# A change to a kernel

A Trainium2 kernel in raw Bass. Each change is traced through the code before it is run; then its result is given, and at the end why.

## The inputs

From the reference program:

~~~python
D_MODEL = 1024
BATCH = 1
SEQ = 512
DEPTH = 1
HEAD_DIM = 64
DIL_GROUPS = ((128, 1), (512, 4), (2048, 16))
DIL_HEADS_PER_GROUP = 4
N_DIL_HEADS = DIL_HEADS_PER_GROUP * len(DIL_GROUPS)
N_SB_HEADS = 8
DIL_WIDTH = N_DIL_HEADS * HEAD_DIM
DIL_OUT_WIDTH = DIL_HEADS_PER_GROUP * HEAD_DIM
SB_WIDTH = N_SB_HEADS * HEAD_DIM
D_FF = 4 * D_MODEL
BLOCK = 128
RMS_EPS = 1e-6
NEG_INF = -1e30
IN_COLS = 3 * DIL_WIDTH + 3 * SB_WIDTH + 2 * D_MODEL
SPLITS = (DIL_WIDTH, 2 * DIL_WIDTH, 3 * DIL_WIDTH,
          3 * DIL_WIDTH + SB_WIDTH, 3 * DIL_WIDTH + 2 * SB_WIDTH, 3 * DIL_WIDTH + 3 * SB_WIDTH,
          3 * DIL_WIDTH + 3 * SB_WIDTH + D_MODEL)
CHUNK = 64
N_META = 16
EPS = 1e-6
POOL_WIDTH = 512
POOL_GROUPS = 4
POOL_GROUP_DIM = POOL_WIDTH // POOL_GROUPS
POOL_WINDOWS = (2, 4, 8, 16)
GLA_HEADS = 4
GLA_DK = 64
GLA_DV = 128
GLA_KEY = GLA_HEADS * GLA_DK
GLA_VAL = GLA_HEADS * GLA_DV
GLA_GATE_RANK = 16
GLA_TAU = 16.0
D_FF_2 = 4 * D_MODEL
def setup_inputs(seed=0):
    out = dict(first_inputs(seed))
    for name, value in second_inputs(seed + 1).items():
        if name != "x":
            out[name + "_2"] = value
    return out
def setup_inputs(seed=0):
    import zlib
    import numpy as np
    out = dict(_drawn_inputs(seed))
    spreads = {}
    factors = {'norm_mix_g': 4.122,
     'b_gate': 8.0,
     'b_gate_2': 3.797,
     'gla_norm_2': 4.107,
     'norm_mlp_g': 4.287}
    for name, (base, spread) in spreads.items():
        noise = np.random.default_rng([zlib.crc32(name.encode()), seed]).standard_normal(out[name].shape)
        drawn = base * np.exp(spread * noise) if base else spread * noise
        out[name] = __import__('jax').numpy.asarray(drawn.astype(out[name].dtype))
    for name, factor in factors.items():
        out[name] = (out[name] * factor).astype(out[name].dtype)
    return out
~~~

## The kernel

This version passes the check below. Parts that the changes do not touch are left out, as marked.

~~~python
from contextlib import ExitStack
import concourse.bass as bass
from concourse import mybir
F32 = mybir.dt.float32
F32R = mybir.dt.float32r
I32 = mybir.dt.int32
BF16 = mybir.dt.bfloat16
U32 = mybir.dt.uint32
ALU = mybir.AluOpType
ACT = mybir.ActivationFunctionType
AX_X = mybir.AxisListType.X
P = 128
DM = 1024
KT = DM // P
S1 = 512
META = 16
S2 = META + S1
ONE, ALL, REAL = 1, 2, 3
HALF2 = S2 // 2
DH = 64
# ... lines 21 to 24 left out
EPS = 1.0e-6
# ... lines 26 to 29 left out
CH, NCH = 64, 9
PADL = NCH * CH
# ... lines 32 to 34 left out
LEVELS = (64, 32, 16, 8, 4, 2)
WINDOWS = (2, 4, 8, 16)
G_MLP, G_FIN, G_MIX2, G_FFN2, G_FIN2, B_GATE, B_GATE2, POOL_SC, GLA_G, G_MIX, NVEC = (
# ... lines 38 to 40 left out
T2_K, T2_LR, T2_Q, T2_A, T2_V, T2_R, T2_PM, T2_GY = (
    T2, T2 + 2, T2 + 3, T2 + 5, T2 + 9, T2 + 13, T2 + 17, T2 + 18)
T2_GB = T2_GY + 16
T2_GO = T2_GB + 8
# ... lines 45 to 49 left out
N2_POOL, N2_PM, N2_O, N2_M, N2_FFN = N2_MIX + 8, N2_MIX + 12, N2_MIX + 16, N2_MIX + 20, N2_MIX + 28
N2_HID = N2_FFN + 8
def staged(n):
    return n + 1 - sum(KT for n0 in (N_MIX, N_MLP, N2_MIX, N2_FFN) if n0 < n)
def make_loads():
    loads, t = [], 0
    def add(name, at, kt, slabs):
# ... lines 57 to 59 left out
    def wide(name, base, tiles, kt=KT):
# ... lines 61 to 97 left out
def make_between():
    between = {t: [] for t in range(T2, T2_MLP)}
    between[T2_LR + 1] += [("gate_up",)]
    between[T2_LR + 2] += [("decay",)]
    for g in range(4):
        between[T2_A + g + 2] += [("pool_split", g)]
        between[T2_V + g + 1] += [("v_rows", g)]
    units = 2 * (len(LEVELS) + 3)
    t = T2_A
    for y in range(units + 2):
        if y < units:
            between[t] += [("unit_d", y)]
        if 0 <= y - 1 < units:
            between[t] += [("unit_qk", y - 1)]
        if 0 <= y - 2 < units:
            between[t] += [("unit_mm", y - 2)]
        t += 1
        if t == T2_PM:
            t += 1
# ... lines 117 to 131 stand in the diff
    between = make_between()
    slab = {}
    for p, (_, _, kt, n, t) in enumerate(loads):
        for i in range(n):
            slab[t + i] = (p, i, kt, n)
    def weight_view(name, at, kt, cols):
        if name == "pool_mix":
            return d["w_pool_mix_2"][0].rearrange("g c e -> c g e")
        if name in ("mlp_out", "mlp_out_2"):
            c, i = at
# ... lines 142 to 148 left out
    with ctx:
        def sb(name, shape, dt=F32):
            return ctx.enter_context(nc.sbuf_tensor(name, shape, dt))
        def sem(name):
            return ctx.enter_context(nc.semaphore(name))
        X = sb("X", [P, KT, S2])
# ... lines 155 to 159 left out
        SQ = sb("SQ", [P, 2, META + S2])
        SS, RS = sb("SS", [P, S2]), sb("RS", [P, S2])
        ident, ones = sb("ident", [P, P]), sb("ones", [P, P])
        vecT = sb("vecT", [P, NVEC])
        halfb = sb("halfb", [P, 16])
        wgu = sb("wgu", [32, 256])
        stat = sb("stat", [P, 5, 16])
        ebe = sb("ebe", [P, 2, NCH])
        masks = sb("masks", [P, 6, CH])
# ... lines 169 to 171 left out
        ps = ctx.enter_context(nc.psum_tensor("ps", [P, 8, 512], F32))
        def region(at, *shape):
            n = 1
            for s in shape:
                n *= s
            assert at + n <= AR, (at, shape)
            v = arena[:, at:at + n]
            if len(shape) == 2:
                v = v.rearrange("p (a b) -> p a b", a=shape[0])
            return v
# ... lines 182 to 206 left out
        k2, q2 = region(0, 2, PADL), region(1152, 2, S1)
        bS = region(2176, 2, PADL)
        la = region(3328, 2, PADL)
        Kn = region(3328, 2, CH * 8)
        GB2 = region(0, 8, S1)
# ... lines 212 to 231 stand in the diff
        msq = region(10264, KT, META)
        RS1 = region(4480, S1)
        wsum = SQ
        Y = region(0, 8, S1)
        ON = region(4096, 4, DM)
# ... lines 237 to 239 left out
        r_tok = stat[:, 4, 0:4]
        params_in, gain_in = sem("params_in"), sem("gain_in")
        x_in = [sem(f"x_in{i}") for i in range(4)]
        w_landed = [sem("w_landed0"), sem("w_landed1")]
        w_first, xt_copied_act = sem("w_first"), sem("xt_copied_act")
        x_summed, x_diag = sem("x_summed"), sem("x_diag")
        hi_ready, lo_ready = sem("hi_ready"), sem("lo_ready")
        slab_done, evac_done = sem("slab_done"), sem("evac_done")
        f_ready, hi_split, act_ready = sem("f_ready"), sem("hi_split"), sem("act_ready")
        sq_ready, ss_done = sem("sq_ready"), sem("ss_done")
        stat_done, ms_ready, sqrt_ready, rstd_ready = (
            sem("stat_done"), sem("ms_ready"), sem("sqrt_ready"), sem("rstd_ready"))
        consts_ready, pool_step = sem("consts_ready"), sem("pool_step")
        di_ready, dist_step = sem("di_ready"), sem("dist_step")
        bias_ready = sem("bias_ready")
        gain_psum, gain_ready, late_scaled = sem("gain_psum"), sem("gain_ready"), sem("late_scaled")
        vec_psum, vec_ready, halfb_ready = sem("vec_psum"), sem("vec_ready"), sem("halfb_ready")
        xt_psum, xt_copied, meta_psum, meta_copied = (
            sem("xt_psum"), sem("xt_copied"), sem("meta_psum"), sem("meta_copied"))
        vtrans_done, vnat_copied = sem("vtrans_done"), sem("vnat_copied")
        gate_done = sem("gate_done")
        scores_done, logits_done, max_done, negmax_ready, probs_ready = (
            sem("scores_done"), sem("logits_done"), sem("max_done"), sem("negmax_ready"), sem("probs_ready"))
        pt_psum, pt_copied, pv_done, rden_done, o_norm = (
            sem("pt_psum"), sem("pt_copied"), sem("pv_done"), sem("rden_done"), sem("o_norm"))
        oT_psum, oa_hi, oa_ready = sem("oT_psum"), sem("oa_hi"), sem("oa_ready")
        sb_scores, sb_rest, sb_take, sb_scan, sb_probs = (
            sem("sb_scores"), sem("sb_rest"), sem("sb_take"), sem("sb_scan"), sem("sb_probs"))
        restart_ready, futureb_ready = sem("restart_ready"), sem("futureb_ready")
        sb_pt_psum, sb_pt_copied, sb_pv = sem("sb_pt_psum"), sem("sb_pt_copied"), sem("sb_pv")
        ob_hi, ob_ready = sem("ob_hi"), sem("ob_ready")
        gain2_ready, meta_sum, meta_hi, meta_split = (
            sem("gain2_ready"), sem("meta_sum"), sem("meta_hi"), sem("meta_split"))
        sq2_ready, ss2_done, sqrt1_ready, ms1_step = (
            sem("sq2_ready"), sem("ss2_done"), sem("sqrt1_ready"), sem("ms1_step"))
        x_normed = sem("x_normed")
        zeros2_ready = sem("zeros2_ready")
        gu_psum, u_ready, u_abs, u_exp, u_ln, la_ready, bs_ready, ebe_ready = (
            sem("gu_psum"), sem("u_ready"), sem("u_abs"), sem("u_exp"), sem("u_ln"), sem("la_ready"),
            sem("bs_ready"), sem("ebe_ready"))
        vr_psum, vr_copied = sem("vr_psum"), sem("vr_copied")
# ... lines 281 to 289 stand in the diff
            sem("y_ready"), sem("y_psum"), sem("y_copied"), sem("y_low"), sem("y_high"), sem("out_done"))
        def dense_psum(t, kind):
            if kind == ONE:
                return ps[:, t % 2, :]
            bank = 2 * ((t + 1) % 2)
# ... lines 295 to 303 stand in the diff
            return ps[:, bank:bank + 2, :].rearrange("p a b -> p (a b)")
        def width(kind):
            return S2 if kind == ALL else S1
        def raw_half(p_slot, half, kt, n):
            return raw[:, p_slot, 0:kt * n * P].rearrange("p (k n) -> p k n", k=kt)[
                :, :, half * P:(half + 1) * P]
        def raw_slab(t):
            p, half, kt, n = slab[t]
            return raw_half(p % 2, half, kt, n)
        def lr_slab(col):
            return w_slab(wh, T2_LR % 2, KT)[:, :, col:col + 16]
        def w_slab(w, slot, kt):
            return w[:, slot, 0:kt * P].rearrange("p (k n) -> p k n", k=kt)
# ... lines 317 to 334 left out
        def level_ref(y):
            l, j = y // 2, y % 2
            c0 = 1 if l < len(LEVELS) else 0
            b = LEVELS[l] if l < len(LEVELS) else CH
            at = b // 2 - 1 if l < len(LEVELS) else CH - 1
            v = bS[:, j, c0 * CH:(c0 + 8) * CH].rearrange("p (a b) -> p a b", b=b)
            return v, v[:, :, at:at + 1].to_broadcast([P, S1 // b, b]), b
        U_DIAG, U_END, U_START = 2 * len(LEVELS), 2 * len(LEVELS) + 2, 2 * len(LEVELS) + 4
# ... lines 343 to 348 left out
        def _(sp):
            def load_x(i):
                at = slice(i * 256, (i + 1) * 256)
# ... lines 352 to 364 left out
            def load(p):
                name, at, kt, n, t = loads[p]
# ... lines 367 to 371 left out
            def mlp_loads(which, w1, w2):
                t0, _, p0 = MLPS[which]
                with sp.Fori(0, CHUNKS - 1) as c:
                    for i in range(8):
                        sp.wait_ge(lo_ready, t0 + 16 * c + 2 * i - 2)
                        if i < 4:
                            src = w1[:, bass.ds(c * DM + i * 256, 256)]
                        else:
                            src = w2[bass.ds(c * DM, DM), (i - 4) * 256:(i - 3) * 256]
# ... lines 381 to 410 left out
        def _(pool):
# ... lines 412 to 422 left out
            for c in range(4):
                rows = slice(32 * c, 32 * c + 32)
# ... lines 425 to 506 left out
        def _(act):
            def convert(t):
                if t >= T_END:
                    return
                p, half, kt, n = slab[t]
# ... lines 512 to 524 left out
            def square(norm, m, kind):
# ... lines 526 to 528 left out
                src = X[:, m, S2 - width(kind):S2]
# ... lines 530 to 622 left out
            for a in range(4):
                if a >= 1:
                    act.wait_ge(x_summed, a)
                act.activation(SQ[:, :, :].rearrange("p a b -> p (a b)")[:, 0:DM], xnat[:, a, :], ACT.Square,
                               accum_out=stat[:, 4, 4 + a:5 + a]).then_inc(x_summed, 1)
# ... lines 628 to 646 left out
            def dil_exp(u):
# ... lines 648 to 650 left out
                for b in range(2):
                    x = 2 * u + b
                    act.activation(Lg[u % 2][:, b, 0:ncol], Lg[u % 2][:, b, 0:ncol], ACT.Exp,
                                   bias=stat[:, 1, x:x + 1], scale=0.125,
                                   accum_out=stat[:, 2, x:x + 1]).then_inc(probs_ready, 1)
            def dil_copy(u):
# ... lines 657 to 660 left out
                act.activation(PT[:, :, 0:c1 + 2 * P], ps[:, 4:6, 0:c1 + 2 * P], ACT.Copy).then_inc(pt_copied, 1)
            def oa_hi_copy(k):
                act.wait_ge(oT_psum, k + 1)
                act.activation(oa_view(Bh, 3 - k), oT_view, ACT.Copy).then_inc(oa_hi, 1)
# ... lines 665 to 692 left out
            def sb_copy(w):
# ... lines 694 to 697 left out
                act.activation(PTb[:, :, 0:nk], ps[:, 4:6, 0:nk], ACT.Copy).then_inc(sb_pt_copied, 1)
            def ob_hi_copy(k):
                n = 3 - k
                act.wait_ge(sb_pv, 4 * k + 4)
                act.activation(Bh[:, 2:6, n * P:(n + 1) * P],
                               ps[:, ob_bank(n), :].rearrange("p (a b) -> p a b", a=4), ACT.Copy).then_inc(ob_hi, 1)
# ... lines 704 to 721 left out
            act.preload_act_table(ACT.Sqrt)
# ... lines 723 to 725 left out
                feed(1, N_MLP + m, m, G_MLP, ONE, Bh, lambda: act.wait_ge(evac_done, T_OUT + m + 1))
            convert(T_MLP + 1)
            stats(1)
            mlp(ONE)
            def decay_exp():
# ... lines 731 to 737 stand in the diff
                    act.wait_ge(u_abs, j + 1)
                    act.activation(e, e, ACT.Exp, scale=-1.0).then_inc(u_exp, 1)
                    act.wait_ge(u_exp, j + 1)
                    act.activation(e, e, ACT.Ln, bias=1.0).then_inc(u_ln, 1)
                for j in range(2):
                    act.wait_ge(bs_ready, j + 1)
                    act.activation(ebe[:, j, :], bS[:, j, CH - 1:PADL:CH], ACT.Exp, scale=1.0 / TAU)\
                       .then_inc(ebe_ready, 1)
            def job(what):
                kind = what[0]
                if kind == "decay":
# ... lines 749 to 760 stand in the diff
                    if l == U_DIAG // 2:
                        return
                    x = exp_no(y)
                    e = Ed[:, x % 2, :]
                    if y < U_START:
# ... lines 766 to 769 left out
                    else:
                        act.wait_ge(qk_ready, y - 2 + 1)
                        act.activation(e, bS[:, j, CH:], ACT.Exp, scale=1.0 / TAU).then_inc(d_exp, 1)
                elif kind == "unit_mm":
                    y = what[1]
# ... lines 775 to 793 stand in the diff
                    split(n, Ah[:, h, 0:S1], F[:, n % 2, 0:S1])
                elif kind == "pool_split":
                    g = what[1]
                    n = N2_POOL + g
                    split(n, Ah[:, g, 0:S1], F[:, n % 2, 0:S1])
            def evac(t):
# ... lines 800 to 803 left out
                elif T2_R <= t < T2_PM:
# ... lines 805 to 808 left out
                    act.activation(G2[:, i % 2, :], sr[:, i, :], ACT.Tanh, scale=0.5).then_inc(silu_tanh, 1)
# ... lines 810 to 813 left out
                elif T2_GO <= t < T2_OUT:
                    n = N2_M + t - T2_GO
                    if t == T2_GO:
                        act.wait_ge(slab_done, T2_GO)
                    split(n, Bh[:, t - T2_GO, 0:S1], F[:, n % 2, 0:S1])
            for t in range(T2, T2_OUT):
                if t > T2:
                    convert(t + 1)
                if t == T2:
                    act.wait_ge(ms_ready, 3)
                    act.activation(RS[:, :], RS[:, :], ACT.Sqrt).then_inc(sqrt_ready, 1)
                    act.activation(RS1, RS1, ACT.Sqrt).then_inc(sqrt1_ready, 1)
# ... lines 826 to 837 left out
            act.activation(r_tok, r_tok, ACT.Sqrt).then_inc(sqrt_ready, 1)
# ... lines 839 to 844 left out
        def _(dve):
# ... lines 846 to 856 left out
            def split(n, lo, src, hi):
                dve.wait_ge(hi_split, n + 1)
                dve.tensor_tensor(lo, src, hi, ALU.subtract).then_inc(act_ready, 1)
            def add_square(norm, m, kind):
# ... lines 861 to 864 left out
                dve.tensor_tensor(SS[:, 0:w], SS[:, 0:w], SQ[:, f % 2, 0:w], ALU.add).then_inc(ss_done, 1)
# ... lines 866 to 1003 left out
            def qkv_a(t, src):
# ... lines 1005 to 1007 left out
                dst = qa[:, i, :] if i < 6 else ka[:, i - 6, :] if i < 12 else vt[:, i % 2, :]
# ... lines 1009 to 1021 left out
            for t in range(T_QKV_A + 3, T_GATE_A + 1):
                dve.wait_ge(slab_done, t)
                dst, src = qkv_a(t - 1, dense_psum(t - 1, ONE))
# ... lines 1025 to 1123 left out
            for m in range(KT):
# ... lines 1125 to 1131 left out
                dve.tensor_tensor(f, f, GA[:, m, :], ALU.add).then_inc(f_ready, 1)
# ... lines 1133 to 1144 left out
            def first_stats():
                dve.wait_ge(stat_done, 3)
                dve.tensor_scalar(RS1, ps[:, 7, :], 1.0 / DM, EPS, ALU.mult, ALU.add).then_inc(ms1_step, 1)
                dve.wait_ge(ms1_step, 1)
                dve.tensor_scalar(RS[:, META:S2], RS1, EPS, None, ALU.mult).then_inc(ms1_step, 1)
# ... lines 1150 to 1155 left out
                dve.reciprocal(RS[:, :], RS[:, :]).then_inc(rstd_ready, 1)
                dve.wait_ge(rstd_ready, 3)
            def residual(m):
                if m == 0:
                    dve.wait_ge(sqrt1_ready, 1)
                    dve.reciprocal(RS1, RS1).then_inc(ms1_step, 1)
# ... lines 1162 to 1168 left out
            def silu(i):
                dve.wait_ge(silu_tanh, i + 1)
                dve.scalar_tensor_tensor(out=sr[:, i, :], in0=G2[:, i % 2, :], scalar=1.0, in1=sr[:, i, :],
                                         op0=ALU.add, op1=ALU.mult).then_inc(silu_done, 1)
            def evac(t):
# ... lines 1174 to 1177 left out
                elif t < T2_A:
                    dve.wait_ge(slab_done, t + 1)
                    dve.scalar_tensor_tensor(out=q2[:, t - T2_Q, :], in0=dense_psum(t, REAL), scalar=0.125,
                                             in1=RS[:, META:S2], op0=ALU.mult, op1=ALU.mult).then_inc(evac_done, 1)
# ... lines 1182 to 1190 left out
                elif t == T2_PM:
                    dve.wait_ge(slab_done, t + 1)
                    for g in range(4):
                        n = N2_PM + g
                        dve.wait_ge(act_ready, n - 1)
                        dve.tensor_scalar(F[:, n % 2, 0:S1], pool_bank(g), vecT[:, POOL_SC + g:POOL_SC + g + 1], None,
                                          ALU.mult).then_inc(f_ready, 1)
                        if g >= 1:
                            mixed_lo(g - 1)
                    dve.wait_ge(f_ready, staged(N2_PM + 3))
# ... lines 1201 to 1203 left out
                elif t < T2_GB:
                    i = t - T2_GY
                    if i == 0:
                        dve.wait_ge(silu_done, 4)
                    if i % 4 < 2:
                        scaled(t, G2[:, i % 2, :], REAL)
# ... lines 1210 to 1216 stand in the diff
                elif t < T2_OUT:
                    m = t - T2_GO
                    n = N2_M + m
                    f, g = F[:, n % 2, 0:S1], G2[:, m % 2, :]
                    gated(t, 24 + m, GB2[:, m, :], g, REAL)
# ... lines 1222 to 1224 left out
                    dve.tensor_tensor(f, ma[:, m, :], g, ALU.add).then_inc(f_ready, 1)
            def job(what):
                kind = what[0]
                if kind == "gate_up":
                    for j in range(2):
                        dve.wait_ge(gu_psum, j + 1)
                        dve.tensor_scalar(tokens(UU[:, j, :], 2), ps[:, 4 + 2 * j:6 + 2 * j, 0:HALF2],
                                          vecT[:, B_GATE2 + j:B_GATE2 + j + 1], None, ALU.add).then_inc(u_ready, 1)
# ... lines 1233 to 1241 left out
                elif kind == "unit_d":
# ... lines 1243 to 1247 left out
                    if x >= 2:
                        dve.wait_ge(qk_ready, (y - 2 if y < U_DIAG else y - 4) + 1)
                    dve.tensor_tensor(Ed[:, x % 2, :].rearrange("p (a b) -> p a b", b=b), v, ref, ALU.subtract)\
                       .then_inc(d_ready, 1)
                elif kind == "unit_qk":
                    y = what[1]
                    l, j = y // 2, y % 2
                    if l == U_DIAG // 2:
                        dve.sem_inc(qk_ready, 1)
# ... lines 1257 to 1260 left out
                    if y < U_DIAG:
# ... lines 1262 to 1264 left out
                        dve.tensor_tensor(Kp[:, j, :], k2[:, j, CH:], e, ALU.mult).then_inc(qk_ready, 1)
                    elif y < U_START:
                        dve.wait_ge(mm_done, U_DIAG - 2 + j + 1)
                        dve.tensor_tensor(Kp[:, j, :], k2[:, j, 0:8 * CH], e, ALU.mult).then_inc(qk_ready, 1)
                    else:
                        dve.tensor_tensor(Qs[:, j, :], q2[:, j, :], e, ALU.mult).then_inc(qk_ready, 1)
                    dve.wait_ge(qk_ready, y + 1)
                elif kind == "unit_mm":
                    y = what[1]
                    l, j = y // 2, y % 2
# ... lines 1275 to 1289 stand in the diff
                    dve.wait_ge(ebe_ready, 2)
# ... lines 1291 to 1297 stand in the diff
                        else:
                            ins = dve.scalar_tensor_tensor(out=dst, in0=st[:, j, (c - 1) * P:c * P],
                                                           scalar=ebe[:, j, c:c + 1], in1=kv,
# ... lines 1301 to 1331 stand in the diff
                    w = WINDOWS[g]
                    n = N2_POOL + g
                    f = F[:, n % 2, 0:S1]
                    dve.wait_ge(win_done, (g + 1) * (g + 2) // 2)
                    dve.scalar_tensor_tensor(out=f, in0=wsum[:, g % 2, META:S2], scalar=1.0 / w,
                                             in1=apad[:, g % 2, META:], op0=ALU.mult, op1=ALU.subtract)\
                       .then_inc(f_ready, 1)
# ... lines 1339 to 1371 left out
            dve.tensor_scalar(r_tok, ps[:, 7, 0:4], 1.0 / DM, EPS, ALU.mult, ALU.add).then_inc(ms_ready, 1)
            dve.wait_ge(sqrt_ready, 5)
            dve.reciprocal(r_tok, r_tok).then_inc(rstd_ready, 1)
# ... lines 1375 to 1380 left out
        def _(pe):
# ... lines 1382 to 1511 left out
            def dil_scores(u):
# ... lines 1513 to 1515 left out
                for b in range(2):
                    rows = slice(DH * b, DH * b + DH)
                    pe.matmul(ps[:, 2 + b, 0:c1], qa[rows, jp, n * P:(n + 1) * P],
                              ka[rows, jp, (n + 1 - nb) * P:(n + 1) * P], start=True, stop=True)
                for g in (1, 2):
                    i, col = 2 * g + jp, c1 + (g - 1) * w
                    for c in range(4):
                        for b in range(2):
                            rows = slice(DH * b, DH * b + DH)
# ... lines 1525 to 1542 left out
            def dil_pv(u):
# ... lines 1544 to 1549 left out
                for b in range(2):
                    j = 2 * jp + b
                    for i in range(nb):
                        pe.matmul(ps[:, 7, j * DH:(j + 1) * DH], PT[:, b, i * P:(i + 1) * P],
                                  Vna[:, n + 1 - nb + i, j * DH:(j + 1) * DH], start=(i == 0), stop=False,
                                  skip_group_check=True)
                    for g in (1, 2):
                        head, col = 4 * g + j, c1 + (g - 1) * P
                        for c in range(4):
                            mm = pe.matmul(ps[32 * c:32 * c + 32, 7, j * DH:(j + 1) * DH],
                                           PT[0:w, b, col + 32 * c:col + 32 * c + 32],
                                           Vna[0:w, c, head * DH:(head + 1) * DH], start=False, stop=(g == 2),
                                           skip_group_check=True)
# ... lines 1563 to 1592 left out
            def sb_scores_mm(w):
# ... lines 1594 to 1598 left out
                for b in range(2):
                    rows = slice(DH * b, DH * b + DH)
# ... lines 1601 to 1658 left out
            def first_stats():
                pe.wait_ge(ss_done, 16)
                pe.matmul(ps[:, 7, :], ones[:, :], SS[:, 0:S1], start=True, stop=True)
                pe.wait_ge(ss2_done, 8)
                pe.matmul(ps[:, 6, :], ones[:, :], SS2[:, META:S2], start=True, stop=True)
                pe.matmul(ps[:, 5, 0:META], ones[:, :], SS2[:, 0:META], start=True, stop=True).then_inc(stat_done, 1)
            pe.wait_ge(meta_split, 1)
            slab_with_stats(T2, (Bh, Bl), ALL, split_ready(N2_MIX), first_stats)
            def job(what):
                kind = what[0]
                if kind == "gate_up":
                    pe.wait_ge(evac_done, T2_LR + 1)
                    pe.wait_ge(ms_ready, 3)
                    for j in range(2):
                        for half in range(2):
                            mm = pe.matmul(ps[:, 4 + 2 * j + half, 0:HALF2], wgu[:, j * P:(j + 1) * P],
                                           lr[0:32, half * HALF2:(half + 1) * HALF2], start=True, stop=True)
# ... lines 1676 to 1697 stand in the diff
                    l, j = y // 2, y % 2
# ... lines 1699 to 1767 stand in the diff
                        for i, (a, b) in enumerate(((h, Ah), (h, Al), (l, Ah))):
                            mm = pe.matmul(pool_bank(g), a[:, g, :], b[:, g, 0:S1], start=(i == 0), stop=(i == 2))
                    mm.then_inc(slab_done, 1)
                elif T2_GY <= t < T2_GB and (t - T2_GY) % 4 >= 2:
                    full_slab(t, Ah, Al, 4, REAL, split_ready(N2_PM))
                elif T2_GO <= t:
                    full_slab(t, Ah, Al, 0, REAL, split_ready(N2_O))
                elif t == T2_LR:
                    slab_start(t)
                    for k in range(KT):
                        for b in (Bh, Bl):
                            for half in range(2):
                                mm = pe.matmul(dense_psum(t, ALL)[:, half, :], w_slab(wh, t % 2, KT)[:, k, :],
                                               b[:, k, half * HALF2:(half + 1) * HALF2],
# ... lines 1782 to 1816 left out
~~~

## The check

Each version is built for the chip and then run in the instruction-level simulator with its race detector on. The run must end, and the outputs must be finite and agree with the reference within bounds. A version can fail by a data race, a semaphore race, a deadlock, NaN or inf, wrong values, a read of memory that it has not written, or a refusal by the build. The simulator fills memory that was never written with NaN and refuses most reads of bytes that still belong to an earlier tile.

## Change 1, to the kernel above

~~~diff
--- before.py
+++ after.py
@@ -117,15 +117,13 @@
     assert t <= T2_GY + 8
     between[T2_GY + 8] += [("kv", 0)]
     between[T2_GY + 9] += [("kv", 1)]
-    t = T2_GY + 13
     for j in range(2):
-        at = t + 4 * j
-        between[at] += [("o_mm", j, 0)]
-        between[at + 1] += [("o_mm", j, 1)]
-        between[at + 2] += [("o_stat", 2 * j), ("o_stat", 2 * j + 1)]
-        between[at + 3] += [("o_norm", 2 * j)]
-        between[at + 5] += [("o_norm", 2 * j + 1)]
-    assert t + 9 < T2_GO
+        t = T2_GY + 11 + 4 * j
+        between[t] += [("o_mm", j)]
+        between[t + 1] += [("o_sq", j)]
+        between[t + 2] += [("o_scale", j)]
+        between[t + 3] += [("o_norm", 2 * j)]
+        between[t + 5] += [("o_norm", 2 * j + 1)]
     return between
 def build(nc, d):
     loads, first_mlp, second_mlp = make_loads()
@@ -212,20 +210,18 @@
         Ed = region(4480, 2, S1)
         Qp, Kp = region(5504, 2, S1), region(6528, 2, S1)
         st = region(4480, 2, 8 * P)
-        osb = region(6528, 2, S1)
-        osb2 = region(3328, 2, S1)
+        On, osq = region(6528, 2, S1), region(3328, 8, P)
         sc = region(7552, 2, S1)
-        Vn = region(8576, 2, NCH * P)
-        Qs = region(10880, 2, S1)
-        sr = region(11904, 4, S1)
-        apad = region(11904, 2, S2)
-        G2 = region(13952, 2, S1)
-        reset = region(13952, PADL)
-        UU = region(14976, 2, S2)
-        E2 = region(16032, S2)
-        lr = region(16560, S2)
-        v2 = region(17088, 4, PADL)
-        ma = region(14976, 8, S1)
+        Vn = region(8576, 5, 4 * P)
+        Qs = region(11136, 2, S1)
+        sr = region(12160, 4, S1)
+        apad = region(12160, 2, S2)
+        G2 = region(14208, 2, S1)
+        reset = region(14208, PADL)
+        UU = region(15232, 2, S2)
+        E2 = lr = region(16288, S2)
+        v2 = region(16816, 4, PADL)
+        ma = region(15232, 8, S1)
         SQ2, SS2 = region(8576, 2, S1), region(9600, S2)
         gain2 = region(10128, KT)
         meta2 = region(10136, KT, META)
@@ -281,9 +277,9 @@
         d_ready, d_abs, d_exp, qk_ready, mm_done, sc_done = (
             sem("d_ready"), sem("d_abs"), sem("d_exp"), sem("qk_ready"), sem("mm_done"), sem("sc_done"))
         kn_psum, kn_copied, kv_psum, st_done = sem("kn_psum"), sem("kn_copied"), sem("kv_psum"), sem("st_done")
-        o_psum, o_copied, o_sq, o_stat, o_ms, o_sqrt, o_rstd, o_scaled = (
-            sem("o_psum"), sem("o_copied"), sem("o_sq"), sem("o_stat"), sem("o_ms"), sem("o_sqrt"),
-            sem("o_rstd"), sem("o_scaled"))
+        o_psum, o_sq, o_ms, o_sqrt, o_rstd, o_copied, o_turned = (
+            sem("o_psum"), sem("o_sq"), sem("o_ms"), sem("o_sqrt"), sem("o_rstd"), sem("o_copied"),
+            sem("o_turned"))
         win_done = sem("win_done")
         silu_tanh, silu_done = sem("silu_tanh"), sem("silu_done")
         y_ready, y_psum, y_copied, y_low, y_high, out_done = (
@@ -295,9 +291,11 @@
             if kind == REAL:
                 return ps[:, bank, :]
             return ps[:, bank:bank + 2, 0:HALF2]
+        def parity_rows(r):
+            return slice(CH - CH * r, 2 * CH - CH * r)
         def pool_bank(g):
             slot = 2 * ((T2_PM + 1) % 2)
-            return ps[:, (slot, slot + 1, 5, 7)[g], :]
+            return ps[:, (slot, slot + 1, 6, 7)[g], :]
         def tokens(ap, kind):
             return ap.rearrange("p (a b) -> p a b", a=2) if kind == ALL else ap
         def flat(bank):
@@ -731,7 +729,7 @@
                 act.preload_act_table_set(EXP_LN_SET)
                 for j in range(2):
                     u, e = UU[:, j, :], E2
-                    act.wait_ge(u_ready, j + 1)
+                    act.wait_ge(u_ready, 2)
                     if j == 1:
                         act.wait_ge(la_ready, 1)
                     act.activation(e, u, ACT.Abs).then_inc(u_abs, 1)
@@ -749,12 +747,13 @@
                     decay_exp()
                 elif kind == "v_rows":
                     h = what[1]
-                    for g, (c0, nc_) in enumerate(((0, 4), (4, 4), (8, 1))):
-                        act.wait_ge(vr_psum, 3 * h + g + 1)
-                        beta = 64 * (h % 2)
-                        act.activation(Vn[beta:beta + 64, h // 2, c0 * P:(c0 + nc_) * P],
-                                       ps[beta:beta + 64, 5 + 2 * ((3 * h + g) % 2), 0:nc_ * P], ACT.Copy)\
-                           .then_inc(vr_copied, 1)
+                    act.wait_ge(vr_psum, h + 1)
+                    act.activation(Vn[:, 0:4, h * P:(h + 1) * P],
+                                   ps[:, 6 + h % 2, :].rearrange("p (m d) -> p m d", m=4), ACT.Copy)\
+                       .then_inc(vr_copied, 1)
+                    if h == 3:
+                        act.wait_ge(vr_psum, 5)
+                        act.activation(Vn[0:CH, 4, :], ps[0:CH, 6, :], ACT.Copy).then_inc(vr_copied, 1)
                 elif kind == "unit_d":
                     y = what[1]
                     l, j = y // 2, y % 2
@@ -775,19 +774,21 @@
                     if U_END <= y < U_START:
                         j = y - U_END
                         act.wait_ge(kn_psum, j + 1)
-                        act.activation(Kn[:, j, :], ps[:, 4 + 2 * j, :], ACT.Copy).then_inc(kn_copied, 1)
-                elif kind == "o_mm":
-                    j, piece = what[1:]
-                    if piece == 0:
-                        return
-                    act.wait_ge(o_copied, j + 1)
-                    if j >= 1:
-                        act.wait_ge(o_stat, 2 * j)
-                    act.activation(osb2, osb, ACT.Square).then_inc(o_sq, 1)
-                elif kind == "o_stat":
-                    h = what[1]
-                    act.wait_ge(o_ms, h + 1)
-                    act.activation(SQ[:, h % 2, 0:S1], SQ[:, h % 2, 0:S1], ACT.Sqrt).then_inc(o_sqrt, 1)
+                        act.activation(Kn[:, j, :], ps[:, 6 + j, :], ACT.Copy).then_inc(kn_copied, 1)
+                elif kind == "o_sq":
+                    j = what[1]
+                    act.wait_ge(o_psum, j + 1)
+                    if j == 1:
+                        act.wait_ge(o_sq, 8)
+                    for x in range(8):
+                        hh, r, i = x // 4, x // 2 % 2, x % 2
+                        act.activation(osq[:, x, :], ps[:, 4 + 2 * hh + r, i * P:(i + 1) * P], ACT.Square,
+                                       accum_out=stat[:, 0, 8 * j + x:8 * j + x + 1]).then_inc(o_sq, 1)
+                elif kind == "o_scale":
+                    j = what[1]
+                    act.wait_ge(o_ms, j + 1)
+                    r = stat[:, 1, 8 * j:8 * j + 8]
+                    act.activation(r, r, ACT.Sqrt).then_inc(o_sqrt, 1)
                 elif kind == "o_norm":
                     h = what[1]
                     n = N2_O + h
@@ -1210,7 +1211,7 @@
                     else:
                         m = i // 4 * 2 + i % 2
                         if m == 0:
-                            dve.wait_ge(vr_psum, 12)
+                            dve.wait_ge(vr_psum, 5)
                         gated(t, 16 + m, G2[:, i % 2, :], ma[:, m, :], REAL)
                 elif t < T2_GO:
                     scaled(t, GB2[:, t - T2_GB, :], REAL)
@@ -1275,15 +1276,16 @@
                     if y >= U_END:
                         return
                     dve.wait_ge(mm_done, y + 1)
-                    src = ps[:, 4 + 2 * j, :]
+                    src = ps[:, 4:6, 0:4 * CH]
+                    dst = sc[:, j, :].rearrange("p (h x) -> p h x", h=2)
                     if l == 0:
-                        dve.tensor_copy(sc[:, j, :], src).then_inc(sc_done, 1)
+                        dve.tensor_copy(dst, src).then_inc(sc_done, 1)
                     else:
                         dve.wait_ge(sc_done, y - 1)
                         dve.copy_predicated(
-                            sc[:, j, :].rearrange("p (a b) -> p a b", b=CH),
-                            masks[:, l - 1, :].bitcast(U32).unsqueeze(1).to_broadcast([P, NCH - 1, CH]),
-                            src.rearrange("p (a b) -> p a b", b=CH)).then_inc(sc_done, 1)
+                            dst.rearrange("p h (a b) -> p h a b", b=CH),
+                            masks[:, l - 1, :].bitcast(U32).unsqueeze(1).unsqueeze(1).to_broadcast([P, 2, 4, CH]),
+                            src.rearrange("p h (a b) -> p h a b", b=CH)).then_inc(sc_done, 1)
                 elif kind == "kv":
                     j = what[1]
                     dve.wait_ge(kv_psum, j + 1)
@@ -1291,7 +1293,7 @@
                     if j == 0:
                         dve.wait_ge(kn_psum, 2)
                     for c in range(8):
-                        kv = flat(4 + 2 * j)[:, c * P:(c + 1) * P]
+                        kv = ps[:, 4 + 2 * j + c % 2, c // 2 * P:(c // 2 + 1) * P]
                         dst = st[:, j, c * P:(c + 1) * P]
                         if c == 0:
                             ins = dve.tensor_copy(dst, kv)
@@ -1301,31 +1303,35 @@
                                                            op0=ALU.mult, op1=ALU.add)
                         ins.then_inc(st_done, 1)
                         dve.wait_ge(st_done, 8 * j + c + 1)
-                elif kind == "o_mm":
-                    j, piece = what[1:]
-                    if piece == 0:
-                        return
-                    dve.wait_ge(o_psum, j + 1)
-                    if j >= 1:
-                        dve.wait_ge(f_ready, staged(N2_O + 2 * j - 1))
-                    dve.tensor_copy(osb, ps[:, 4:6, :]).then_inc(o_copied, 1)
-                elif kind == "o_stat":
-                    h = what[1]
-                    dve.wait_ge(o_stat, h + 1)
-                    dve.tensor_scalar(SQ[:, h % 2, 0:S1], ps[:, 6 + h % 2, :], 4.0 / P, 4.0 * EPS, ALU.mult, ALU.add)\
+                elif kind == "o_scale":
+                    j = what[1]
+                    r = stat[:, 1, 8 * j:8 * j + 8]
+                    dve.wait_ge(o_sq, 8 * j + 8)
+                    dve.tensor_scalar(r, stat[:, 0, 8 * j:8 * j + 8], 4.0 / P, 4.0 * EPS, ALU.mult, ALU.add)\
                        .then_inc(o_ms, 1)
+                    dve.wait_ge(o_sqrt, j + 1)
+                    dve.reciprocal(r, r).then_inc(o_rstd, 1)
+                    dve.wait_ge(o_rstd, j + 1)
+                    if j == 1:
+                        dve.wait_ge(o_turned, 2)
+                    for hh in range(2):
+                        dve.tensor_tensor(On[:, hh, :].rearrange("p (r i d) -> p r i d", r=2, i=2),
+                                          ps[:, 4 + 2 * hh:6 + 2 * hh, 0:2 * P].rearrange("p r (i d) -> p r i d", i=2),
+                                          r[:, 4 * hh:4 * hh + 4].rearrange("p (r i) -> p r i", r=2).unsqueeze(3)
+                                          .to_broadcast([P, 2, 2, P]), ALU.mult).then_inc(o_copied, 1)
                 elif kind == "o_norm":
                     h = what[1]
-                    o, r = osb[:, h % 2, :], SQ[:, h % 2, 0:S1]
-                    dve.wait_ge(o_sqrt, h + 1)
-                    dve.reciprocal(r, r).then_inc(o_rstd, 1)
-                    dve.wait_ge(o_rstd, h + 1)
-                    dve.tensor_tensor(o, o, r, ALU.mult).then_inc(o_scaled, 1)
-                    dve.wait_ge(o_scaled, h + 1)
+                    dve.wait_ge(o_turned, h + 1)
                     n = N2_O + h
                     f = F[:, n % 2, 0:S1]
-                    dve.scalar_tensor_tensor(out=f, in0=o, scalar=vecT[:, GLA_G + h:GLA_G + h + 1],
-                                             in1=sr[:, h, :], op0=ALU.mult, op1=ALU.mult).then_inc(f_ready, 1)
+                    for q in range(2):
+                        half = slice(q * 4 * CH, (q + 1) * 4 * CH)
+                        ins = dve.scalar_tensor_tensor(
+                            out=f[:, half].rearrange("p (e t) -> p e t", e=4),
+                            in0=ps[:, 1 + 2 * (h % 2), :].rearrange("p (e q t) -> p q e t", e=4, q=2)[:, q],
+                            scalar=vecT[:, GLA_G + h:GLA_G + h + 1],
+                            in1=sr[:, h, half].rearrange("p (e t) -> p e t", e=4), op0=ALU.mult, op1=ALU.mult)
+                    ins.then_inc(f_ready, 1)
                     split(n, Al[:, h, 0:S1], f, Ah[:, h, 0:S1])
                 elif kind == "pool_split":
                     g = what[1]
@@ -1676,22 +1682,18 @@
                         mm.then_inc(gu_psum, 1)
                 elif kind == "v_rows":
                     h = what[1]
-                    beta = 64 * (h % 2)
                     pe.wait_ge(evac_done, T2_V + h + 1)
-                    for g, (c0, nc_) in enumerate(((0, 4), (4, 4), (8, 1))):
-                        x = 3 * h + g
-                        if x >= 2:
-                            pe.wait_ge(vr_copied, x - 1)
-                        else:
-                            pe.wait_ge(u_ready, 2)
-                        for i in range(nc_):
-                            c = c0 + i
-                            dst = ps[beta:beta + 64, 5 + 2 * (x % 2), i * P:(i + 1) * P]
-                            v = v2[:, h, c * CH:(c + 1) * CH]
-                            if beta == 0:
-                                mm = pe.transpose(dst, v, ident[:, :])
-                            else:
-                                mm = pe.matmul(dst, v, ident[:, :], start=True, stop=True)
+                    if h >= 2:
+                        pe.wait_ge(vr_copied, h - 1)
+                    else:
+                        pe.wait_ge(u_ready, 2)
+                    for m in range(4):
+                        mm = pe.transpose(ps[:, 6 + h % 2, m * P:(m + 1) * P], v2[:, h, m * P:(m + 1) * P], ident[:, :])
+                    mm.then_inc(vr_psum, 1)
+                    if h == 3:
+                        pe.wait_ge(vr_copied, 3)
+                        for g in range(4):
+                            mm = pe.transpose(ps[0:CH, 6, g * P:(g + 1) * P], v2[:, g, 4 * P:PADL], ident[:, :])
                         mm.then_inc(vr_psum, 1)
                 elif kind == "unit_mm":
                     y = what[1]
@@ -1699,69 +1701,76 @@
                     if y >= U_START:
                         return
                     pe.wait_ge(qk_ready, y + 1)
-                    if y >= 2:
-                        pe.wait_ge(sc_done, min(y - 1, U_END))
+                    if y >= 1:
+                        pe.wait_ge(sc_done, min(y, U_END))
                     if y < U_END:
                         Q, K = (Qp, Kp) if l < U_DIAG // 2 else (q2, k2)
                         k0 = 0 if l < U_DIAG // 2 else CH
                         for c in range(8):
+                            i, r = c // 2, c % 2
                             for hh in range(2):
                                 b = 64 * hh
-                                mm = pe.matmul(ps[b:b + 64, 4 + 2 * j, c * CH:(c + 1) * CH],
+                                mm = pe.matmul(ps[parity_rows(r), 4 + hh, i * CH:(i + 1) * CH],
                                                K[b:b + 64, j, k0 + c * CH:k0 + (c + 1) * CH],
                                                Q[b:b + 64, j, c * CH:(c + 1) * CH], start=True, stop=True)
                         mm.then_inc(mm_done, 1)
                     else:
-                        pe.wait_ge(sc_done, U_END)
-                        for c in range(8):
-                            for hh in range(2):
-                                b = 64 * hh
-                                mm = pe.matmul(ps[b:b + 64, 4 + 2 * j, c * CH:(c + 1) * CH],
-                                               Kp[b:b + 64, j, c * CH:(c + 1) * CH], ident[b:b + 64, b:b + 64],
-                                               start=True, stop=True)
+                        for m in range(4):
+                            mm = pe.transpose(ps[:, 6 + j, m * P:(m + 1) * P], Kp[:, j, m * P:(m + 1) * P], ident[:, :])
                         mm.then_inc(kn_psum, 1)
                 elif kind == "kv":
                     j = what[1]
                     pe.wait_ge(kn_copied, 2)
-                    pe.wait_ge(vr_copied, 12)
+                    pe.wait_ge(vr_copied, 5)
                     for c in range(8):
+                        i, rows = c // 2, slice(CH * (c % 2), CH * (c % 2) + CH)
                         for hh in range(2):
                             b = 64 * hh
-                            mm = pe.matmul(ps[b:b + 64, 4 + 2 * j + c // 4, (c % 4) * P:(c % 4 + 1) * P],
-                                           Kn[b:b + 64, j, c * CH:(c + 1) * CH],
-                                           Vn[b:b + 64, j, c * P:(c + 1) * P], start=True, stop=True)
+                            mm = pe.matmul(ps[b:b + 64, 4 + 2 * j + c % 2, i * P:(i + 1) * P],
+                                           Kn[rows, j, i * P + b:i * P + b + 64],
+                                           Vn[rows, i, (2 * j + hh) * P:(2 * j + hh + 1) * P], start=True, stop=True)
                     mm.then_inc(kv_psum, 1)
                 elif kind == "o_mm":
-                    j, piece = what[1:]
-                    if piece == 0:
-                        if j == 0:
-                            pe.wait_ge(st_done, 16)
-                            pe.wait_ge(qk_ready, U_START + 2)
-                        else:
-                            pe.wait_ge(o_copied, j)
-                    for c in range(1 + 4 * piece, 5 + 4 * piece):
-                        at = slice((c - 1) * CH, c * CH)
+                    j = what[1]
+                    if j == 0:
+                        pe.wait_ge(st_done, 16)
+                        pe.wait_ge(qk_ready, U_START + 2)
+                    else:
+                        pe.wait_ge(o_copied, 2)
+                    for i in range(2):
+                        quads = [(4 * q + 2 * i + r, q, r) for r in range(2) for q in range(2)]
                         for hh in range(2):
-                            b = 64 * hh
-                            pe.matmul(ps[:, 4 + hh, at], Vn[b:b + 64, j, c * P:(c + 1) * P], sc[b:b + 64, j, at],
-                                      start=True, stop=False, skip_group_check=True)
-                        for hh in range(2):
-                            b = 64 * hh
-                            mm = pe.matmul(ps[:, 4 + hh, at], st[b:b + 64, j, (c - 1) * P:c * P],
-                                           Qs[b:b + 64, j, at], start=False, stop=True, skip_group_check=True)
-                    if piece == 1:
-                        mm.then_inc(o_psum, 1)
-                elif kind == "o_stat":
-                    h = what[1]
-                    pe.wait_ge(o_sq, h // 2 + 1)
-                    if h >= 2:
-                        pe.wait_ge(o_ms, h - 1)
-                    pe.matmul(ps[:, 6 + h % 2, :], ones[:, :], osb2[:, h % 2, :], start=True, stop=True)\
-                      .then_inc(o_stat, 1)
+                            h = 2 * j + hh
+                            for c, q, r in quads:
+                                rows = parity_rows(r)
+                                pe.matmul(ps[CH * q:CH * q + CH, 4 + 2 * hh + r, i * P:(i + 1) * P],
+                                          sc[rows, j, hh * 4 * CH + c // 2 * CH:hh * 4 * CH + (c // 2 + 1) * CH],
+                                          Vn[rows, (c + 1) // 2, h * P:(h + 1) * P],
+                                          start=True, stop=False, skip_group_check=True)
+                        for c, q, r in quads:
+                            for hh in range(2):
+                                b = 64 * hh
+                                mm = pe.matmul(ps[CH * q:CH * q + CH, 4 + 2 * hh + r, i * P:(i + 1) * P],
+                                               Qs[b:b + 64, j, c * CH:(c + 1) * CH],
+                                               st[b:b + 64, j, c * P:(c + 1) * P],
+                                               start=False, stop=True, skip_group_check=True)
+                    mm.then_inc(o_psum, 1)
+                elif kind == "o_scale":
+                    j = what[1]
+                    if j == 1:
+                        pe.wait_ge(f_ready, staged(N2_O + 1))
+                    for hh in range(2):
+                        pe.wait_ge(o_copied, 2 * j + hh + 1)
+                        for r in range(2):
+                            for i in range(2):
+                                e = 2 * i + r
+                                mm = pe.transpose(ps[:, 1 + 2 * hh, e * P:(e + 1) * P],
+                                                  On[:, hh, (2 * r + i) * P:(2 * r + i + 1) * P], ident[:, :])
+                        mm.then_inc(o_turned, 1)
             for t in range(T2, T2_OUT):
                 if t == T2_PM:
                     slab_start(t)
-                    pe.wait_ge(vr_copied, 12)
+                    pe.wait_ge(vr_copied, 5)
                     h, l = w_slab(wh, t % 2, 4), w_slab(wl, t % 2, 4)
                     for g in range(4):
                         pe.wait_ge(act_ready, N2_POOL + g + 1)
~~~

### Trace

1. The diff in order.
- `make_between`: per j, `o_mm`, `o_sq`, `o_scale` and two `o_norm` jobs start at T2_GY+11+4j.
- Regions: `On`/`osq` replace `osb`/`osb2`; Vn becomes [5, 512]; later regions shift; `E2 = lr`.
- Semaphores: `o_stat` and `o_scaled` go, `o_turned` comes.
- `parity_rows` is added; `pool_bank` 5 becomes 6.
- ACT: `decay_exp` wait, `v_rows` (banks 6/7), Kn copy (banks 6+j), `o_sq`, `o_scale`.
- DVE: `vr_psum` 5, scores from banks 4:6, kv banks by parity, `o_scale`, `o_norm` from banks 1/3.
- PE: v transposes, scores, kn transposes, kv, `o_mm`, `o_scale`.

2. Regions. Vn is 8576 to 11136, Qs to 12160, sr to 14208, G2 to 15232, UU to 16288, E2/lr to 16816, v2 to 19120, ma 15232 to 19328. The old v2 ended at 17088+2304 = 19392, so the top falls. Does E2 overwrite lr while PE still reads it? ACT now has `act.wait_ge(u_ready, 2)`; u_ready 2 follows gu_psum 2, which follows the last lr matmul. Closed. Does ma overwrite v2? `dve.wait_ge(vr_psum, 5)` comes before m = 0, and the fifth increment is on the last v transpose group. `On` covers Kp (6528 to 7552); DVE has already waited `kn_psum` 2. `osq` covers Kn (3328 to 4352); `o_psum` comes after the kv matmuls on PE, whose matmuls the Trainium skill (TensorE page) says complete in program order. GB2 reaches 4096, and m = 6 is written at T2_GY+23, after DVE waited `o_sq` 16 at T2_GY+17.

3. v_rows. h = 0 and 1 use banks 6 and 7 after u_ready 2, by which gate_up's banks 4 to 7 were read. h = 2 waits vr_copied 1 and h = 3 waits 2. The tail goes to bank 6 after vr_copied 3, which is h = 2's copy. ACT copies at vr_psum h+1, then the tail at 5. The totals are 5 and 5, matching all the changed waits. Vn[64:128, 4] is never written; is it read? For c = 7, r = 1 and `parity_rows(1)` is 0:64, slot (7+1)//2 = 4. For c = 6 the slot is 3. kv reaches slot 3 only. No unwritten read.

4. Scores. Query chunk c = 2i+r goes to partitions 64:128 when r = 0 and 0:64 when r = 1, bank 4+hh, column i*64. It is padded chunk c+1, whose v rows lie at parity (c+1)%2: the same halves. Masks served heads on rows 0:64 and 64:128 before, so both halves already hold them. The `copy_predicated` views are all [P, 2, 4, 64]. One bank pair now serves both j: PE waits `sc_done` y, so y = 1 waits 1, y = 13 waits 13, and y = 14 waits 14. Each DVE read is finished before the next write. y = 0 has no such wait, but qk_ready 1 follows the decay chain, which follows u_ready 2. DVE's own `sc_done` y-1 orders the overwrite of sc[j].

5. Pool banks are now slot, slot+1, 6, 7. PE waits vr_copied 5 first. Kn transposes into 6 and 7 come at T2_GY+4 and +5 after qk_ready 15; DVE in `evac(T2_PM)` already waited `f_ready` for the last pool read. Closed.

6. Kn and kv. Kp chunk pair m transposes to [token, (hh, dk)]; kv takes rows 64*(c%2), columns i*128+64hh, and Vn slot i: the same padded chunk. The output bank is 4+2j+c%2, column i*128; DVE reads `c // 2 * P` of that bank. kn_copied 2 frees banks 6/7, and sc_done 14 frees 4/5.

7. o_mm and written bits. For i = 0, each (hh, r, q) has one start in bank 4+2hh+r, partitions 64q, then the state matmul accumulates, and only then does i = 1 start. The skill's PSUM page says a start clears bits over the bank and written quadrants, not data; no group is open when i = 1 clears them. Indices: st[c*P] is the state after padded chunk c, used by padded chunk c+1; Qs[c*64] is the real chunk. Correct.

8. Row tiles in o_mm. Bank 4 gets sc from rows 64:128 and then Qs from rows 0:64; bank 7 gets rows 0:64 and then 64:128. The PSUM page warns that different row tiles writing one bank at once collide. Does anything separate them? Bank 4's two sc matmuls are followed by six to banks 5, 6 and 7 before its Qs matmul; bank 7's are followed by five others before its own. Program order with completion order gives the sums, but no semaphore stands between. This remains the least certain access; sequential PE execution would be clean.

9. o_sq, o_scale. x = 4hh+2r+i in `stat[:, 0, 8j+x]` matches the `r` view (r, i). DVE waits o_sq 8 then 16, o_sqrt 1 then 2, o_rstd 1 then 2. On's second write waits o_turned 2. o_mm j = 1 waits o_copied 2; the copies follow the ACT reads through o_sq. The factors 4/P and 4*EPS are retained.

10. Deadlock? PE `o_scale` waits for DVE's `o_copied` in the same slot T2_GY+13. The printed PE loop opens with `if t == T2_PM:` and the slab branches, so the slab is issued ahead of the jobs. DVE's job then needs ACT's sqrt in slot 13 and o_psum from slot 11. The order advances. For j = 1, PE waits `staged(N2_O + 1)`, given by o_norm 1 at T2_GY+16, one slot before.

11. Transposed output. Block e = 2i+r in bank 1+2hh holds (q, t), and chunk 4q+e is the true token order. `o_norm` takes q's half as (e t), matching f and sr. Banks 1/3: slabs from T2_GY on are REAL and use banks 0/2 only; the pool read of slot+1 was waited. The f_ready increment sits on the second half only; DVE's queue is strict FIFO, so the first half precedes it.

12. Weighing. No fault certain on any schedule appeared. The riskiest access is bank 4/7 by two row tiles, separated by intervening PE matmuls in program order; the new same-slot PE wait is closed by slabs preceding jobs. Left-out loop tails carry some doubt. The forecast is a pass.

Verdict before the run: it passes the check (chance of passing: 80 in 100).

### Result

The version failed with a data race.

~~~text
PsumBankConflict: PSUM bank conflict (core 0): PE WRITE(ps) and the earlier PE WRITE(ps) both use PSUM bank 4, partitions 0-31, and nothing orders them: the earlier instruction is PE instruction #4828 and engine PE is only synchronized with PE instructions through #4803. PSUM collision: two Tensor Engine matmuls from different row tiles (stationary operands at SBUF partitions 64 and 0, tiling mode 64x64) write the same PSUM bank quadrant (partitions 0-63 and 0-63) without ordering. The PE array runs different row tiles of one tiling mode concurrently; on trn2 this is NRT error 1004 (PSUM_COLLISION) at 4 or more fp32 columns per matmul and silently wrong sums at 1-2 columns.
Prior Instruction I-8420 :  PE Matmult wait:S[qk_ready]>=18 out=[dt.float32@ps_set+2048:[[4096, 64], [1, 128]]] in=[dt.float32@arena_set+1253760:[[19456, 64], [1, 128]], dt.float32@arena_set+1252736:[[19456, 64], [1, 64]]] start_tensor_calc=True stop_tensor_calc=False tile_size=(64, 64) tile_position=(64, 0) 
Current Instruction I-8428 :  PE Matmult out=[dt.float32@ps_set+2048:[[4096, 64], [1, 128]]] in=[dt.float32@arena_set+4480:[[19456, 64], [1, 128]], dt.float32@arena_set+11136:[[19456, 64], [1, 64]]] start_tensor_calc=False stop_tensor_calc=True tile_size=(64, 64) tile_position=(0, 0) 
~~~

## Trying a fix

Step 8 found it: `sc` (7552, partition 64), then `Qs` (11136, partition 0), eight instructions apart in bank 4. Banks 4 and 7 switch row tiles again from `i` = 0's state to `i` = 1's scores. PE needs completion waits at all three changes per `j`.

~~~diff
--- before.py
+++ after.py
@@ -278,7 +278,7 @@
             sem("d_ready"), sem("d_abs"), sem("d_exp"), sem("qk_ready"), sem("mm_done"), sem("sc_done"))
         kn_psum, kn_copied, kv_psum, st_done = sem("kn_psum"), sem("kn_copied"), sem("kv_psum"), sem("st_done")
-        o_psum, o_sq, o_ms, o_sqrt, o_rstd, o_copied, o_turned = (
+        o_psum, o_sq, o_ms, o_sqrt, o_rstd, o_copied, o_turned, o_part = (
             sem("o_psum"), sem("o_sq"), sem("o_ms"), sem("o_sqrt"), sem("o_rstd"), sem("o_copied"),
-            sem("o_turned"))
+            sem("o_turned"), sem("o_part"))
         win_done = sem("win_done")
         silu_tanh, silu_done = sem("silu_tanh"), sem("silu_done")
@@ -1740,12 +1740,16 @@
                     for i in range(2):
                         quads = [(4 * q + 2 * i + r, q, r) for r in range(2) for q in range(2)]
+                        if i == 1:
+                            pe.wait_ge(o_part, 3 * j + 2)
                         for hh in range(2):
                             h = 2 * j + hh
                             for c, q, r in quads:
                                 rows = parity_rows(r)
-                                pe.matmul(ps[CH * q:CH * q + CH, 4 + 2 * hh + r, i * P:(i + 1) * P],
+                                mm = pe.matmul(ps[CH * q:CH * q + CH, 4 + 2 * hh + r, i * P:(i + 1) * P],
                                           sc[rows, j, hh * 4 * CH + c // 2 * CH:hh * 4 * CH + (c // 2 + 1) * CH],
                                           Vn[rows, (c + 1) // 2, h * P:(h + 1) * P],
                                           start=True, stop=False, skip_group_check=True)
+                        mm.then_inc(o_part, 1)
+                        pe.wait_ge(o_part, 3 * j + 2 * i + 1)
                         for c, q, r in quads:
                             for hh in range(2):
@@ -1755,4 +1759,6 @@
                                                st[b:b + 64, j, c * P:(c + 1) * P],
                                                start=False, stop=True, skip_group_check=True)
+                        if i == 0:
+                            mm.then_inc(o_part, 1)
                     mm.then_inc(o_psum, 1)
                 elif kind == "o_scale":
~~~

Each phase's last matmul raises `o_part`, and PE waits before changing row tiles: counts 1, 2, 3 for `j` = 0 and 4, 5, 6 for `j` = 1. Matmuls complete in order, so each wait covers its whole phase. `o_copied` already separates the two `j`. Eight semaphores replace the original eight, so the total does not grow. The later normalisation and transposes have not been reached yet and may hide another fault, but their counts and aliases agree. Chance of passing: 86 in 100.

The patched version passed the check.

The run confirms the missing completion order: with `o_part` between phases, the check passes, and the later transposes and normalisation hide no second fault that it finds; the patched version was not run on a chip. The patch cures the fault and keeps the change, but matmuls into banks 5 and 6 wait too, although neither of those banks changes its row tile. "Each phase's last matmul raises `o_part`" is false: the `i` = 1 state phase raises `o_psum`.

## Why change 1 failed

The deciding rule stands in the message and on the Trainium skill's PSUM page: issue order does not order different row tiles of one tiling mode into one quadrant of a bank. The row tile of the `sc` product follows `r`, that of the state product `hh`, so banks 5 and 6 keep one tile each. The removed `o_mm` used rows `b:b + 64` for both products in bank `4 + hh`, one tile per bank.

A chip may be exposed too: that page measured an error at 4 or more columns, and these matmuls have 128. Whether this pair, with seven matmuls issued between, overlaps in time is not run.

The trace in hindsight. Step 8 found the place and both banks, with correct counts of the matmuls between. It then assumed that "Program order with completion order gives the sums", and step 12 let "intervening PE matmuls in program order" close it. Spacing is not a wait. The page that step 8 itself cited says that software must synchronize different row tiles, so a wait was needed and none is printed between the two products. Step 12's "No fault certain on any schedule appeared" is false for that reason.

Step 8 also left out the reverse crossing, from the `i` = 0 state matmuls to the `i` = 1 `sc` matmuls. Step 7 judged that passage only by written bits.

Step 10 inferred that slabs precede jobs from a loop whose job calls are not printed. The patched version keeps those jobs and ends, so no deadlock arises there.

To carry over. When a change alters the operand rows or the output banks of matmuls, accumulating or not, tabulate row tile against bank and quadrant for every matmul. Where one quadrant of a bank gets two row tiles of one tiling mode, require a PE wait, directly or through another engine's semaphore, for the earlier matmul to complete, or an explicit drain of PE between the two, since intervening matmuls are no substitute.
